# A change to a kernel

A Trainium2 kernel in Tile for eight cores. Each change is traced through the code before it is run; then its result is given, and at the end why.

## The inputs

From the reference program:

~~~python
D_MODEL = 1024
BATCH = 1
SEQ = 512
DEPTH = 2
GRID_W = 64
CTX_LEN = 256
N_MIXERS = 2
EPS = 1e-6
D_RNN = D_MODEL
RG_BLOCKS = 8
RG_BW = D_RNN // RG_BLOCKS
CONV_W = 4
LRU_C = 8.0
HEAD_DIM = 128
N_HEADS = D_MODEL // HEAD_DIM
N_KV = 2
GROUPS = N_HEADS // N_KV
Q_BLOCK = 128
ROPE_THETA = 10000.0
ROPE_AXIS_DIM = HEAD_DIM // 2
ROPE_NFREQ = ROPE_AXIS_DIM // 2
D_FF = 2816
N_EXPERTS = 8
TOP_K = 2
D_FF_EXPERT = 3584
MOE_BLOCK = 128
N_A = (DEPTH + 1) // 2
N_B = DEPTH // 2
N_DENSE = (DEPTH + 1) // 2
N_MOE = DEPTH // 2
kernel_name = "hybrid_rglru_gqa_moe_diffusion_block"
~~~

The reference program's inputs, by name, type and shape, before any split over the cores:

~~~text
x: bfloat16 [1, 512, 1024]
c: bfloat16 [1, 1024]
ctx: bfloat16 [1, 256, 1024]
c_ctx: bfloat16 [1024]
ada_w: bfloat16 [2, 1024, 6144]
ada_b: bfloat16 [2, 6144]
norm1_g: bfloat16 [2, 1024]
norm2_g: bfloat16 [2, 1024]
rg_w_in: bfloat16 [1, 1024, 2048]
rg_conv_w: bfloat16 [1, 4, 1024]
rg_conv_b: bfloat16 [1, 1024]
rg_w_a: bfloat16 [1, 2, 8, 128, 128]
rg_b_a: bfloat16 [1, 2, 1024]
rg_w_i: bfloat16 [1, 2, 8, 128, 128]
rg_b_i: bfloat16 [1, 2, 1024]
rg_lam: bfloat16 [1, 2, 1024]
rg_w_out: bfloat16 [1, 1024, 1024]
attn_w_qkv: bfloat16 [1, 1024, 1536]
attn_q_g: bfloat16 [1, 128]
attn_k_g: bfloat16 [1, 128]
attn_w_o: bfloat16 [1, 1024, 1024]
ffn_w1: bfloat16 [1, 1024, 2816]
ffn_w3: bfloat16 [1, 1024, 2816]
ffn_w2: bfloat16 [1, 2816, 1024]
moe_router: bfloat16 [1, 1024, 8]
moe_w1: bfloat16 [1, 8, 1024, 3584]
moe_w3: bfloat16 [1, 8, 1024, 3584]
moe_w2: bfloat16 [1, 8, 3584, 1024]
final_g: bfloat16 [1024]
~~~

## The kernel

This version passes the check below. Parts that the changes do not touch are left out, as marked.

~~~python
import ml_dtypes
import numpy as np
import concourse.bass as bass
import concourse.tile as tile
from concourse import mybir
BF = mybir.dt.bfloat16
F16 = mybir.dt.float16
F32 = mybir.dt.float32
I32 = mybir.dt.int32
AF = mybir.ActivationFunctionType
OP = mybir.AluOpType
AX = mybir.AxisListType
G8 = [list(range(8))]
EIGHT = ("core_a", "core_b", "hbm")
EPS = 1e-6
PREFETCH_DEPTH = 3
def input_shard_spec():
    return {
        "c": (None, EIGHT),
        "c_ctx": (EIGHT,),
        "ada_w": (None, EIGHT, None),
        "rg_conv_w": (None, None, EIGHT),
# ... lines 23 to 64 left out
_TAP = None
def kernel(tc, ins, outs):
    nc = tc.nc
    ins = {k: v[tuple(slice(None) for _ in v.shape)] for k, v in ins.items()}
    out = outs[0][:, :, :]
    V, S, T, P, Y = nc.vector, nc.scalar, nc.tensor, nc.gpsimd, nc.sync
# ... lines 71 to 75 left out
    def XS():
        st = ExitStack()
        stacks.append(st)
        return st
    es = ExitStack()
    def pool(name, bufs=1, stack=None, **kw):
        return (stack or es).enter_context(tc.tile_pool(name=name, bufs=bufs, reuse_waits="tile", **kw))
# ... lines 83 to 107 left out
    ET = mybir.EngineType
    NLE, GELU, SILU = "natural_log_exp_and_others", "gelu_apprx_tanh_and_others", "silu_and_others"
    S.preload_act_table_set(NLE)
    wq = []
    def wload(dst, src):
        i = Y.dma_start(out=dst, in_=src)
        ins_ = i.ins
        if len(wq) >= PREFETCH_DEPTH:
            tc.add_manual_dep(
                ins_, wq[-PREFETCH_DEPTH].name,
                mybir.DependencyInfo(mybir.DependencyClass.Sync, mybir.DependencyReason.DATA),
                reason="weight stream depth",
            )
        wq.append(ins_)
    try:
# ... lines 123 to 125 left out
        iof = res.tile([128, 1024], F16, name="iof")
        P.iota(iof[:], pattern=[[1, 1024]], base=0, channel_multiplier=0, allow_small_or_imprecise_dtypes=True)
        if _TAP:
            tapp = pool("tapp")
            tapb = tapp.tile([128, 768], F32, name="tapb")
            tapb2 = tapp.tile([128, 1536], BF, name="tapb2")
        w13p = pool("w13p")
# ... lines 133 to 138 left out
        cc = cst.tile([128, 2], BF, name="cc")
        Y.dma_start(out=cc[:, 0:1], in_=ins["c"].rearrange("o p -> p o"))
        S.dma_start(out=cc[:, 1:2], in_=ins["c_ctx"].rearrange("(p o) -> p o", o=1))
        adaV = rgp.tile([128, 8192], BF, name="adaV", tag="V")
        adaA, adaB = adaV[:, 0:2048], adaV[:, 2048:6144]
        Y.dma_start(out=adaA, in_=ins["ada_w"][0, :, 0:2048])
        sh = cst.tile([128, 3 * 128 + 24], BF, name="sh")
        Y.dma_start(out=sh[:], in_=t_shared[:, :])
        ident, rot, upper = sh[:, 0:128], sh[:, 128:256], sh[:, 256:384]
        tokc, ecol = sh[:, 384:392].rearrange("p (c q) -> p c q", c=4), sh[:, 392:408].rearrange("p (e c) -> p e c", e=4)
        prow = cst.tile([128, 2, 128], BF, name="prow")
        V.memset(prow[:], 0.0)
        xin = rgp.tile([128, 6, 1024], BF, name="xin", tag="X")
# ... lines 152 to 156 left out
        win = rgp.tile([128, 8, 2, 128], BF, name="win", tag="W")
        ones = cst.tile([128, 128], BF, name="ones")
        V.memset(ones[:], 1.0)
        epsc = cst.tile([128, 3], F32, name="epsc")
# ... lines 161 to 163 left out
        epsc = cst.tile([128, 3], F32, name="epsc")
# ... lines 165 to 171 left out
        th = cst.tile([128, 2], F32, name="th")
        sil = cst.tile([128, 4], F32, name="sil")
# ... lines 174 to 178 left out
        silb = cst.tile([128, 4], BF, name="silb")
# ... lines 180 to 182 left out
        def allgather(dst, src, pat):
            with tc.collective(replica_groups=G8, shared_outs=[dst], sems=1) as ccx:
                (recv,) = ccx.sems
                inc = ccx.remote_dma_broadcast_einops(dst, src, remote_sem=recv, repeat=pat)
                ccx.wait_inc(recv, inc, acquire=[dst])
        def alltoall(dst, src, pat):
            with tc.collective(replica_groups=G8, shared_outs=[dst], sems=1) as ccx:
                (recv,) = ccx.sems
                inc = ccx.remote_dma_broadcast_einops(dst, src, remote_sem=recv, rearrange=pat)
                ccx.wait_inc(recv, inc, acquire=[dst])
        def ada_cols(src, n, dst):
            pt = ps0.tile([128, 48, 4], F32, name="adaps", tag="adaps")
            for j in range(n):
                T.matmul(pt[:, j, :], lhsT=src[:, j * 128 : (j + 1) * 128], rhs=silb[:], start=True, stop=True)
            V.tensor_copy(dst, pt[:, 0:n, 0:2])
            return V.tensor_tensor(dst, in0=dst, in1=pt[:, 0:n, 2:4], op=OP.add)
        pa = act.tile([128, 16, 2], F32, name="pa")
        pa_done = ada_cols(adaA, 16, pa[:])
        modA = cst.tile([128, 16, 2], F32, name="modA")
        ga = act.tile([128, 8, 16, 2], F32, name="ga")
        allgather(ga[:], pa[:], "R p j c -> S p R j c")
        for h in range(2):
# ... lines 205 to 208 left out
            tc.add_manual_dep(wi.ins, pa_done.ins.name, mybir.DependencyInfo(mybir.DependencyClass.Sync, mybir.DependencyReason.DATA), reason="behind the first partial modulation")
# ... lines 210 to 218 left out
        wgate = rgp.tile([128, 4, 128], BF, name="wgate")
        Y.dma_start(out=wgate[:, 0:2, :], in_=ins["rg_w_a"][0].rearrange("d o c f -> c (d o) f"))
        Y.dma_start(out=wgate[:, 2:4, :], in_=ins["rg_w_i"][0].rearrange("d o c f -> c (d o) f"))
        xown = act.tile([96, 1024], BF, name="xown")
        Y.dma_start(out=xown[0:64, :], in_=ins["x"][0][bass.ds(pid * 64, 64), :])
        Y.dma_start(out=xown[64:96, :], in_=ins["ctx"][0][bass.ds(pid * 32, 32), :])
        core = cst.tile([128, 200], F32, name="core")
# ... lines 226 to 229 left out
        adaC = rgp.tile([128, 6144], BF, name="adaC", tag="Z")
        for q in range(6):
            wload(adaC[:, q * 1024 : (q + 1) * 1024], ins["ada_w"][1, :, q * 1024 : (q + 1) * 1024])
        pcol = cst.tile([128, 2, 128], F32, name="pcol")
        def param_cols(q):
            pt = ps0.tile([128, 128], BF, name="ptp", tag="adaps")
            T.transpose(pt[:], prow[:, q, :], ident)
            V.tensor_copy(pcol[:, q, :], pt[:])
# ... lines 238 to 244 left out
        ss = act.tile([128, 6], F32, name="ss")
        rstd = act.tile([128, 6], F32, name="rstd")
        hT = rgp.tile([128, 8, 768], BF, name="hT", tag="Y")
        junk = rgp.tile([128, 2, 1024], BF, name="junk", tag="junk")
        A1 = cst.tile([128, 8, 2], F32, name="A1")
        def x_stats(q):
            for t in (2 * q, 2 * q + 1):
                if t % 2 and q < 2:
                    V.scalar_tensor_tensor(junk[:, 1, :], in0=xin[:, t, :], scalar=1.0, in1=xin[:, t, :], op0=OP.mult, op1=OP.mult, accum_out=ss[:, t : t + 1])
                else:
                    S.activation(junk[:, 0, :], xin[:, t, :], AF.Square, accum_out=ss[:, t : t + 1])
            p2 = slice(2 * q, 2 * q + 2)
            S.activation(rstd[:, p2], ss[:, p2], AF.Ln, scale=1.0 / 1024, bias=epsc[:, 0:1])
            S.activation(rstd[:, p2], rstd[:, p2], AF.Exp, scale=-0.5)
        xtps = {}
        rsb = rgp.tile([128, 768], F32, name="rsb", tag="rsb")
        def x_transpose(q):
            pts = [psx.tile([128, 4, 256], BF, name=f"xtp{h}", tag=f"xtp{h}") for h in range(2)]
            for h in range(2):
                for t in (2 * q, 2 * q + 1):
                    for k in range(4 * h, 4 * h + 4):
                        T.transpose(pts[h][:, k % 4, (t % 2) * 128 : (t % 2) * 128 + 128], xin[:, t, k * 128 : (k + 1) * 128], ident)
            xtps[q] = pts
        def x_evict(q):
            V.tensor_copy(hT[:, 0:4, q * 256 : (q + 1) * 256], xtps[q][0][:])
            S.copy(hT[:, 4:8, q * 256 : (q + 1) * 256], xtps[q][1][:])
        def x_rstd(q):
            dg = rgp.tile([128, 2, 128], BF, name="dg", tag="dg", bufs=2)
            pt = ps0.tile([128, 256], F32, name="prs", tag="adaps")
            for i in range(2):
                V.tensor_scalar(dg[:, i, :], in0=ident, scalar1=rstd[:, 2 * q + i : 2 * q + i + 1], scalar2=None, op0=OP.mult)
            T.matmul(pt[:], lhsT=ones[:], rhs=dg[:].rearrange("p a b -> p (a b)"), start=True, stop=True)
            S.copy(rsb[:, q * 256 : (q + 1) * 256], pt[:])
        psB = XS()
        ps1 = pool("ps1", bufs=1, stack=psB, space=bass.MemoryType.PSUM)
        xbp = rgp.tile([128, 774], BF, name="xbp")
        P.memset(xbp[:], 0.0)
        gel = rgp.tile([128, 768], BF, name="gel")
        pgb = ps1.tile([128, 1024], F32, name="pgb")
        winm_ = attw.tile([128, 2, 8, 2, 128], BF, name="winm", tag="wqkv")
        winm = [winm_[:, c] for c in range(2)]
        bia = act.tile([128, 2, 2], F32, name="bia")
        def w_modulate(c):
            for k in range(8):
                if k % 2 and c == 0:
                    S.activation(winm[c][:, k], win[:, k], AF.Copy, scale=A1[:, k, c : c + 1])
                else:
                    V.tensor_scalar(winm[c][:, k], in0=win[:, k], scalar1=A1[:, k, c : c + 1], scalar2=None, op0=OP.mult)
        shb = act.tile([128, 8, 4], BF, name="shb")
        shl = act.tile([128, 8, 2], F32, name="shl")
        def shift_split():
            V.tensor_copy(shb[:, :, 0:2], modA[:, 0:8, :])
            V.tensor_tensor(shl[:], in0=modA[:, 0:8, :], in1=shb[:, :, 0:2], op=OP.subtract)
            V.tensor_copy(shb[:, :, 2:4], shl[:])
        def shift_bias():
            pt = ps0.tile([128, 2, 4], F32, name="pbi", tag="adaps")
            for h in range(2):
                for k in range(8):
                    T.matmul(pt[:, h, :], lhsT=win[:, k, h, :], rhs=shb[:, k, :], start=(k == 0), stop=(k == 7))
            V.tensor_copy(bia[:], pt[:, :, 0:2])
            V.tensor_tensor(bia[:], in0=bia[:], in1=pt[:, :, 2:4], op=OP.add)
        def w_in(q):
            w = winm[1 if q == 0 else 0]
            c = 1 if q == 0 else 0
            ts = slice(q * 256, (q + 1) * 256)
            px = ps1.tile([128, 512], F32, name="px", tag="px")
            for k in range(8):
                T.matmul(px[:, 0:256], lhsT=w[:, k, 0, :], rhs=hT[:, k, ts], start=(k == 0), stop=(k == 7))
            if q == 2:
                x_rstd(2)
            for k in range(8):
                T.matmul(pgb[:, 256 + q * 256 : 512 + q * 256], lhsT=w[:, k, 1, :], rhs=hT[:, k, ts], start=(k == 0), stop=(k == 7))
            return px
        def x_in(q, px):
            c = 1 if q == 0 else 0
            ts = slice(q * 256, (q + 1) * 256)
            o = (2, 261, 517)[q]
            V.tensor_tensor(xbp[:, o : o + 256], in0=px[:, 0:256], in1=rsb[:, ts], op=OP.mult)
            V.tensor_scalar(xbp[:, o : o + 256], in0=xbp[:, o : o + 256], scalar1=bia[:, 0, c : c + 1], scalar2=None, op0=OP.add)
        gins = []
        def gate_in(q):
            ts = slice(q * 256, (q + 1) * 256)
            c = 1 if q == 0 else 0
            if q == 0:
                gins.append(rgp.tile([128, 768], F32, name="gin", tag="junk"))
            gin = gins[0]
            V.tensor_tensor(gin[:, ts], in0=pgb[:, 256 + q * 256 : 512 + q * 256], in1=rsb[:, ts], op=OP.mult)
            S.activation(gel[:, ts], gin[:, ts], AF.Gelu_apprx_tanh, bias=bia[:, 1, c : c + 1])
        def warm(n, src, bank):
            for _ in range(n):
                T.matmul(bank, lhsT=ident, rhs=src, start=True, stop=True)
# ... lines 336 to 347 left out
        pd = ps1.tile([128, 512], F32, name="pd", tag="px")
        warm(4, xin[:, 1, 0:512], pd[:])
        shift_split()
        w_modulate(1)
# ... lines 352 to 361 left out
        dgw = rgp.tile([128, 4, 128], BF, name="dgw")
# ... lines 363 to 366 left out
        hb = cst.tile([128, 4], F32, name="hb")
        V.tensor_scalar(hb[:], in0=pcol[:, 1, 13:17], scalar1=0.5, scalar2=None, op0=OP.mult)
        nl = cst.tile([128, 2, 2], F32, name="nl")
# ... lines 370 to 375 left out
        xcb = rgp.tile([128, 768], BF, name="xcb")
        psW = XS()
        psw = pool("psw", bufs=2, stack=psW, side="right", space=bass.MemoryType.PSUM)
        for s0, n, o in ((0, 256, 0), (256, 512, 259)):
            pt = psw.tile([128, 1024], F32, name="pt", tag="pt")
# ... lines 381 to 390 left out
        spn = cst.tile([128, 2, 2], F32, name="spn")
# ... lines 392 to 396 left out
        pb = act.tile([128, 80, 2], F32, name="pb")
        for d in range(2):
            if d == 1:
                ada_cols(adaB, 32, pb[:, 0:32, :])
            gtl = rgp.tile([128, 4, 768], F32, name=f"gt{d}", tag="XY"[d])
            gts.append(gtl)
            for g in range(2):
                pt = psw.tile([128, 1024], F32, name="pt", tag="pt")
# ... lines 405 to 410 left out
        gb = rgp.tile([128, 8, 80, 2], F32, name="gb", tag="Z")
        allgather(gb[:], pb[:], "R p j c -> S p R j c")
        modB = cst.tile([128, 80, 2], F32, name="modB")
# ... lines 414 to 420 left out
        def cols3(name, src):
            t = cst.tile([128, 8, 3], F32, name=name)
            P.tensor_copy(t[:, :, 0:2], src[:, :, 0:1].to_broadcast([128, 8, 2]))
            P.tensor_copy(t[:, :, 2:3], src[:, :, 1:2])
            return t[:].rearrange("p k g -> p (k g)").unsqueeze(2).to_broadcast([128, 24, 32])
        def cols1(src):
            return src[:, :, 0:1].to_broadcast([128, 8, 64])
        def scaled(name, sc, g):
            t = cst.tile([128, 8, 2], F32, name=name)
            P.tensor_scalar(t[:], in0=sc, scalar1=1.0, scalar2=32.0, op0=OP.add, op1=OP.mult)
            P.tensor_tensor(t[:], in0=t[:], in1=g.unsqueeze(2).to_broadcast([128, 8, 2]), op=OP.mult)
            return t
# ... lines 433 to 442 left out
        fin2 = cst.tile([128, 8, 1], F32, name="fin2")
        P.tensor_scalar(fin2[:], in0=fing.unsqueeze(2), scalar1=32.0, scalar2=None, op0=OP.mult)
        F4 = cols1(fin2[:])
        wout = rgp.tile([128, 8, 1024], BF, name="wout", tag="V")
        for q in range(8):
            wload(wout[:, q, :], ins["rg_w_out"][0][q * 128 : (q + 1) * 128, :])
        fw1 = ffw.tile([128, 8, 352], BF, name="fw1")
        fw3 = ffw.tile([128, 8, 352], BF, name="fw3")
        fw2 = ffw.tile([128, 3, 1024], BF, name="fw2")
# ... lines 452 to 457 left out
        wqkv = attw.tile([128, 8, 1536], BF, name="wqkv", tag="wqkv")
        for q in range(8):
            wload(wqkv[:, q, :], ins["attn_w_qkv"][0][q * 128 : (q + 1) * 128, :])
        rt = cst.tile([128, 8, 8], BF, name="rt")
        wload(rt[:], ins["moe_router"][0].rearrange("(k p) e -> p k e", p=128))
        def wload13(pl, e, tag=None):
            t = pl.tile([128, 2, 8, 896], BF, name=f"w13_{e}", tag=tag or f"w13_{e}")
            for k in range(8):
                for q, nm in ((0, "moe_w1"), (1, "moe_w3")):
                    wload(t[:, q, k, :], ins[nm][0, e][k * 128 : (k + 1) * 128, :])
            return t
# ... lines 469 to 474 left out
        def decay(d):
            S.activation(aa[d], tr[d], AF.Exp, scale=spn[:, 0, d : d + 1], bias=spn[:, 0, d : d + 1])
        def decay2(d):
            S.activation(hh[d], tr[d], AF.Exp, scale=spn[:, 1, d : d + 1], bias=spn[:, 1, d : d + 1])
            S.activation(tr2[d], hh[d], AF.Ln, scale=-0.99999994, bias=1.0)
            S.activation(tr2[d], tr2[d], AF.Exp, scale=0.5)
# ... lines 481 to 493 left out
        ysd = rgp.tile([128, 8, 96], BF, name="ysd")
# ... lines 495 to 499 left out
        yr = rgp.tile([128, 8, 96], BF, name="yr")
        alltoall(yr[:], ysd[:], "R p S t -> S p R t")
        def grp(ap, n):
            return ap if n == 64 else ap.rearrange("p k (g t) -> p (k g) t", g=3)
        xT = res.tile([128, 8, 96], F32, name="xT")
        pt = psw.tile([128, 8, 96], BF, name="xto", tag="pt")
# ... lines 506 to 511 left out
        class Norm:
            def __init__(self, n, A, B, pp, wk, eng=P, tag="pss"):
                self.eng = eng
                self.n, self.A, self.B = n, A, B
                self.sq = wk.tile([128, 8, n], BF, name="sq", tag="sq")
                self.xa = wk.tile([128, 8, n], F32, name="xa", tag="xa")
                self.rs = wk.tile([128, n], F32, name="rs", tag="rs")
                self.pss = pp.tile([128, n], F32, name="pss", tag=tag)
            def cols(self, t, a, b):
                return t[:, a:b] if self.n == 64 else t[:, 3 * a : 3 * b]
            def part(self, a, b, xt):
                n = self.n
                S.activation(self.sq[:, a:b], xt, AF.Square)
                self.eng.tensor_tensor(grp(self.xa[:, a:b], n), in0=grp(xt, n), in1=self.cols(self.A, a, b), op=OP.mult)
            def sums(self, a, b):
                for k in range(a, b):
                    T.matmul(self.pss[:], lhsT=ones[:], rhs=self.sq[:, k, :], start=(k == 0), stop=(k == 7))
            def rstd(self):
                S.activation(self.rs[:], self.pss[:], AF.Ln, bias=epsc[:, 1:2])
                S.activation(self.rs[:], self.rs[:], AF.Exp, scale=-0.5)
            def out(self, a, b, dst):
                n = self.n
                rsb = self.rs[:].unsqueeze(1).to_broadcast([128, b - a, n])
                if self.B is None:
                    V.tensor_tensor(dst, in0=self.xa[:, a:b], in1=rsb, op=OP.mult)
                else:
                    V.tensor_tensor(self.xa[:, a:b], in0=self.xa[:, a:b], in1=rsb, op=OP.mult)
                    V.tensor_tensor(grp(dst, n), in0=grp(self.xa[:, a:b], n), in1=self.cols(self.B, a, b), op=OP.add)
# ... lines 540 to 542 left out
        wrm = ps2.tile([128, 512], F32, name="wrm")
        warm(16, ysd[:, :, 64:96], wrm[:, 0:256])
        for hb_ in range(2):
            pt = ps2.tile([128, 4, 96], F32, name=f"po{hb_}")
# ... lines 547 to 550 left out
            tm = act.tile([128, 4, 96], F32, name="tm", tag="tm", bufs=2)
# ... lines 552 to 560 left out
        h2s = [act.tile([128, 2, 96], BF, name=f"h2_{h}") for h in range(4)]
        hall_ = rgp.tile([128, 4, 8, 2, 96], BF, name="hall", tag="X")
# ... lines 563 to 572 left out
        hid = rgp.tile([128, 3, 768], BF, name="hid", tag="W")
        YP = ((0, 4), (4, 6), (6, 8))
        yfs = [rgp.tile([128, 8, b - a, 96], BF, name=f"yfs{a}", tag=t)[:] for (a, b), t in zip(YP, ("Y", "junk", "rsb"))]
        yfr_ = rgp.tile([128, 8 * 768], BF, name="yfr", tag="Z")
        yfr = [yfr_[:, a * 768 : b * 768].rearrange("p (r j t) -> p r j t", r=8, j=b - a) for a, b in YP]
        MS = ((0, 128), (128, 128), (256, 96))
        wrm = ps3.tile([128, 512], F32, name="py", tag="py0")
        warm(12, wout[:, 0, 0:512], wrm[:])
        for hf in range(2):
            pts = {}
            for kh in range(4):
                for mi, (m0, mn) in enumerate(MS):
                    for wi_, w in enumerate((fw1, fw3)):
                        if kh == 0:
                            pts[mi, wi_] = ps3.tile([128, 4, 96], F32, name=f"f{mi}{wi_}", tag=f"f{mi}{wi_}")
                        for k in range(2 * kh, 2 * kh + 2):
                            T.matmul(pts[mi, wi_][0:mn], lhsT=w[:, k, m0 : m0 + mn], rhs=hall[kh][:, hf * 4 : hf * 4 + 4, k - 2 * kh, :], start=(k == 0), stop=(k == 7))
                    if kh == 3:
                        sa = act.tile([128, 4, 96], F32, name="sa", tag="sa", bufs=2)
                        S.activation(sa[0:mn], pts[mi, 0][0:mn], AF.Silu)
                        V.tensor_tensor(hid[0:mn, mi, hf * 384 : (hf + 1) * 384].rearrange("p (s t) -> p s t", s=4), in0=sa[0:mn], in1=pts[mi, 1][0:mn], op=OP.mult)
        PT = ("py0", "py1", "f00", "f01", "f10", "f11", "f20", "f21")
        def ffn_out(pi):
            a, b = YP[pi]
            for j in range(a, b):
                for hf in range(2):
                    pt = ps3.tile([128, 4, 96], F32, name="py", tag=PT[(2 * j + hf) % 8])
                    for mi, (m0, mn) in enumerate(MS):
                        T.matmul(pt[:], lhsT=fw2[0:mn, mi, j * 128 : (j + 1) * 128], rhs=hid[0:mn, mi, hf * 384 : (hf + 1) * 384], start=(mi == 0), stop=(mi == 2))
                    if hf:
                        S.copy(yfs[pi][:, hf * 4 : hf * 4 + 4, j - a, :], pt[:])
                    else:
                        V.tensor_copy(yfs[pi][:, hf * 4 : hf * 4 + 4, j - a, :], pt[:])
# ... lines 606 to 617 left out
        wrm = ps4.tile([128, 512], F32, name="wrm")
        for pi, (a, b) in enumerate(YP):
            pt = ps4.tile([128, b - a, 96], F32, name=f"pf{pi}")
            for r in range(8):
                T.matmul(pt[:], lhsT=ident, rhs=yfr[pi][:, r], start=(r == 0), stop=(r == 7))
            tm = act.tile([128, 4, 96], F32, name="tm", tag="tm", bufs=2)
# ... lines 624 to 626 left out
            if pi:
                nrm.sums(*YP[pi - 1])
                warm(2, wqkv[:, 0, 0:512], wrm[:])
        nrm.sums(6, 8)
        warm(6, wqkv[:, 0, 0:512], wrm[:])
        nrm.rstd()
        tap("x2T", xT[:])
        h3 = act.tile([128, 8, 96], BF, name="h3")
# ... lines 635 to 642 left out
        wo = act.tile([128, 8, 1024], BF, name="wo")
# ... lines 644 to 648 left out
        pqs = [ps6.tile([128, 4, 64], F32, name=f"pq{h}", tag=f"b{h}") for h in range(2)]
        pkv = ps6.tile([128, 2, 512], F32, name="pkv", tag="pS", bufs=2)
        pk = pkv[:, 0, 0:192].rearrange("p (g t) -> p g t", g=2)
        pv = ps6.tile([96, 256], F32, name="pv", tag="b2")[:]
        pkr = ps6.tile([128, 2, 512], F32, name="pkr", tag="pS", bufs=2)
        kkp = [pkr[:, 0, 192 * i : 192 * i + 192].rearrange("p (g t) -> p g t", g=2) for i in range(2)]
        zer = act.tile([128, 512], BF, name="zer")
        V.memset(zer[:], 0.0)
        gq = cst.tile([128, 2], F32, name="gq")
        V.tensor_copy(gq[:, 0:1], pcol[:, 1, 19:20])
        V.tensor_scalar(gq[:, 1:2], in0=pcol[:, 1, 20:21], scalar1=float(128 ** 0.5), scalar2=None, op0=OP.mult)
        class QK:
            def __init__(self, pt, nh, n, gcol, dst, nm):
                self.pt, self.nh, self.n, self.gcol, self.dst, self.nm = pt, nh, n, gcol, dst, nm
                mk = lambda nme, dt: act.tile([128, nh, n], dt, name=nme + nm)
                self.sq, self.rs, self.qn, self.qnb = mk("sq", BF), mk("rs", F32), mk("qn", F32), mk("qnb", BF)
                if nm == "k":
                    self.pss, self.pr = kkp
                else:
                    pss = ps6.tile([128, nh, n], F32, name="pss" + nm, tag="b2")
                    pr = ps6.tile([128, nh, n], F32, name="pr" + nm, tag="b3")
                    self.pss, self.pr = pss[:], pr[:]
            def square(self):
                S.activation(self.sq[:], self.pt, AF.Square)
                T.matmul(self.pss, lhsT=ones[:], rhs=self.sq[:], start=True, stop=True)
            def normed(self):
                S.activation(self.rs[:], self.pss[:], AF.Ln, bias=epsc[:, 2:3])
                S.activation(self.rs[:], self.rs[:], AF.Exp, scale=-0.5)
                V.scalar_tensor_tensor(self.qn[:], in0=self.pt, scalar=self.gcol, in1=self.rs[:], op0=OP.mult, op1=OP.mult)
                V.tensor_copy(self.qnb[:], self.qn[:])
                T.matmul(self.pr, lhsT=rot, rhs=self.qnb[:], start=True, stop=True)
            def cosine(self):
                nh, n = self.nh, self.n
                V.tensor_tensor(self.qn[:], in0=self.qn[:], in1=cosT[:, 0:n].unsqueeze(1).to_broadcast([128, nh, n]), op=OP.mult)
            def rope(self):
                nh, n = self.nh, self.n
                V.tensor_tensor(self.rs[:], in0=self.pr, in1=sinT[:, 0:n].unsqueeze(1).to_broadcast([128, nh, n]), op=OP.mult)
                V.tensor_tensor(self.dst, in0=self.qn[:], in1=self.rs[:], op=OP.add)
        ksb = act.tile([128, 2, 96], BF, name="ksb")
        qsb = act.tile([128, 8, 64], BF, name="qsb")
        vsb = act.tile([96, 256], BF, name="vsb")
        kall = act.tile([128, 8, 2, 96], BF, name="kall")
        vall = act.tile([96, 8, 256], BF, name="vall")
        kk = QK(pk, 2, 96, gq[:, 1:2], ksb[:], "k")
        qq = [QK(pqs[h][:], 4, 64, gq[:, 0:1], qsb[:, 4 * h : 4 * h + 4, :], f"q{h}") for h in range(2)]
        def proj_q(h):
            for k in range(8):
                T.matmul(pqs[h // 4][:, h % 4, :], lhsT=wqkv[:, k, h * 128 : (h + 1) * 128], rhs=h3[:, k, 0:64], start=(k == 0), stop=(k == 7))
# ... lines 697 to 717 left out
        oT = act.tile([128, 8, 64], BF, name="oT")
        pSs, pps = {}, {}
        qq[0].normed()
        qq[1].square()
        warm(4, wqkv[:, 0, 0:512], pkr[:, 1, :])
        qq[0].cosine()
        qq[0].rope()
        def scores(gi):
            pS = ps6.tile([128, 2, 512], F32, name="pS", tag="pS", bufs=2)
            for hf in range(2):
                T.matmul(pS[:, hf, 0:384], lhsT=qsb[:, 2 * gi : 2 * gi + 2, :], rhs=kall[:, hf * 4 : hf * 4 + 4, gi // 2, :], start=True, stop=True)
            pSs[gi] = pS
        def softmax(gi):
            pS = pSs[gi]
            mx = act.tile([128, 1], F32, name="mx", tag="mx", bufs=2)
            V.tensor_reduce(mx[:], in_=pS[:, :, 0:384], axis=AX.XY, op=OP.max, negate=True)
            pp_ = act.tile([128, 2, 384], BF, name="pp_", tag="pp_", bufs=2)
            sm = act.tile([128, 1], F32, name="sm", tag="sm", bufs=2)
            S.activation(pp_[:], pS[:, :, 0:384], AF.Exp, bias=mx[:], accum_out=sm[:])
            pps[gi] = (pp_, sm)
        def normalize(gi):
            pp_, sm = pps[gi]
            V.reciprocal(sm[:], sm[:])
            V.tensor_scalar(pp_[:], in0=pp_[:], scalar1=sm[:], scalar2=None, op0=OP.mult)
        pTs = {}
        def transp(gi):
            ppf = pps[gi][0][:].rearrange("p a b -> p (a b)")
            pT = ps6.tile([96, 8, 128], BF, name="pT", tag="b2" if gi < 2 else "pS", bufs=1 if gi < 2 else 2)
            for r in range(8):
                T.transpose(pT[:, r, :], ppf[:, r * 96 : (r + 1) * 96], ident)
            ptT = act.tile([96, 8, 128], BF, name="ptT", tag="ptT", bufs=2)
            (S.copy if gi == 2 else V.tensor_copy)(ptT[:], pT[:])
            pTs[gi] = ptT
        def pv_(gi):
            g = gi // 2
            for r in range(8):
                T.matmul(po[:, gi, :], lhsT=vall[:, r, g * 128 : (g + 1) * 128], rhs=pTs[gi][:, r, :], start=(r == 0), stop=(r == 7))
            V.tensor_copy(oT[:, 2 * gi : 2 * gi + 2, :].rearrange("p h t -> p (h t)"), po[:, gi, :])
        def w_o(gi):
            for j in range(8):
                for h in (2 * gi, 2 * gi + 1):
                    T.matmul(pw[:, j, :], lhsT=wo[:, h, j * 128 : (j + 1) * 128], rhs=oT[:, h, :], start=False, stop=(h == 7 and j == 7))
# ... lines 760 to 766 left out
        po = ps6.tile([128, 4, 128], F32, name="po", tag="b3")
        pw = ps6.tile([128, 8, 64], F32, name="pw", tag="b0")
        T.matmul(pw[:].rearrange("p a b -> p (a b)"), lhsT=ident, rhs=zer[:], start=True, stop=False)
        fil = ps6.tile([128, 512], F32, name="fil", tag="b1")
        warm(6, wqkv[:, 0, 0:512], fil[:])
        normalize(0)
        scores(2)
        softmax(2)
        warm(2, wqkv[:, 0, 0:512], fil[:])
        transp(0)
        normalize(1)
        scores(3)
        softmax(3)
        warm(3, wqkv[:, 0, 0:512], fil[:])
        transp(1)
        pv_(0)
        normalize(2)
        warm(3, wqkv[:, 0, 0:512], fil[:])
        transp(2)
        pv_(1)
# ... lines 787 to 795 left out
        x3 = res.tile([128, 8, 64], F32, name="x3")
        tm3 = act.tile([128, 8, 64], F32, name="tm3")
# ... lines 798 to 803 left out
        wrm = ps6.tile([128, 2, 512], F32, name="wrm", tag="pS", bufs=2)
        wsrc = w13[0][:, 0, 0, 0:512]
        warm(3, wsrc, wrm[:, 0])
        nrm.sums(0, 4)
        warm(1, wsrc, wrm[:, 0])
        nrm.sums(4, 8)
        warm(6, wsrc, wrm[:, 0])
        nrm.rstd()
        tap("x3", x3[:])
        h4 = act.tile([128, 8, 64], F32, name="h4")
        h4b = act.tile([128, 8, 64], BF, name="h4b")
        h4t = [act.tile([64, 512], BF, name=f"h4t{h}") for h in range(2)]
        rtf = cst.tile([128, 8, 8], F32, name="rtf")
        V.tensor_copy(rtf[:], rt[:])
        pl = ps6.tile([64, 8], F32, name="pl", tag="b3")
# ... lines 819 to 826 left out
        for h in range(2):
            pt = ps6.tile([64, 4, 128], BF, name=f"ph4_{h}", tag="pS", bufs=2)
# ... lines 829 to 831 left out
        lg = res.tile([64, 8], F32, name="lg")
        V.tensor_copy(lg[:], pl[:])
        m8 = res.tile([64, 8], F32, name="m8")
        V.max(m8[:], lg[:])
        i8 = res.tile([64, 8], mybir.dt.uint32, name="i8")
        V.max_index(i8[:], m8[:], lg[:])
        gt = res.tile([64, 1], F32, name="gt")
# ... lines 839 to 843 left out
        tk = res.tile([64, 4], F32, name="tk")
# ... lines 845 to 850 left out
        h4a = [moep.tile([128, 4, 512], BF, name=f"h4a{h}") for h in range(2)]
        wrm = ps6.tile([128, 2, 512], F32, name="wrm", tag="pS", bufs=2)
        warm(7, wsrc, wrm[:, 0])
        tka = res.tile([128, 4, 4], F32, name="tka")
        with tc.collective(replica_groups=G8, shared_outs=[tka[:], h4a[0][:], h4a[1][:]], sems=3) as ccx:
# ... lines 856 to 863 left out
        def wload2(q, t):
            w2[q] = t
            for e in range(4):
                wload(t[:, e * 7 : e * 7 + 7, :], ins["moe_w2"][0, e].rearrange("(m p) d -> p m d", p=128)[:, :, q * 256 : (q + 1) * 256])
        w2a = mwk.tile([128, 28, 256], BF, name="w2a")
        wload2(0, w2a[:])
        sab = []
        for q in range(2):
            t = mwk.tile([128, 2, 512], BF, name=f"sab{q}", tag=f"sab{q}")
            P.memset(t[:], 0.0)
            sab.append(t)
        sidx = res.tile([128, 8], F32, name="sidx")
        P.iota(sidx[:], pattern=[[128, 8]], base=0, channel_multiplier=1, allow_small_or_imprecise_dtypes=True)
        yjs = []
        for q in range(2):
            yjs.append([])
            for h in range(2):
                t = mwk.tile([128, 768], BF, name=f"yj{q}{h}", tag=f"yj{q}{h}")
# ... lines 882 to 885 left out
        ps10 = pool("ps10", bufs=1, stack=psK, space=bass.MemoryType.PSUM)
        acc = []
        for q in range(4):
            t = psacc.tile([128, 512], F32, name=f"acc{q}")
            S.activation(t[:].rearrange("p (a b) -> p a b", a=4), ones[:].unsqueeze(1).to_broadcast([128, 4, 128]), AF.Copy, scale=0.0)
            acc.append(t)
        loc = res.tile([128, 4, 2], F32, name="loc")
        V.tensor_scalar(loc[:], in0=tka[:, :, 0:2], scalar1=ebase, scalar2=None, op0=OP.subtract)
        M12 = res.tile([128, 2, 4, 4], BF, name="M12")
        for q in range(2):
            V.tensor_tensor(M12[:, q], in0=ecol, in1=loc[:, :, q].unsqueeze(1).to_broadcast([128, 4, 4]), op=OP.is_equal)
        M = res.tile([128, 16], BF, name="M")
        V.tensor_tensor(M[:], in0=M12[:, 0].rearrange("p e c -> p (e c)"), in1=M12[:, 1].rearrange("p e c -> p (e c)"), op=OP.add)
        pgs = [ps10.tile([128, 512], F32, name=f"pg{q}") for q in range(2)]
        pc = ps10.tile([128, 2, 16], F32, name="pc")
        ptib = ps10.tile([128, 512], F32, name="ptib")
        pti = ptib[:, 0:160].rearrange("p (c q f) -> p c q f", c=4, q=8)
        for i, w_ in ((1, ones[:]), (0, upper)):
            for q in range(2):
                T.matmul(pc[:, i, :], lhsT=w_, rhs=M12[:, q].rearrange("p e c -> p (e c)"), start=(q == 0), stop=(q == 1))
        for q in range(4):
            warm(1, w13[0][:, 0, 0, 0:512], pgs[q % 2][:])
        pcs = res.tile([128, 2, 16], F32, name="pcs")
        V.tensor_copy(pcs[:], pc[:])
        blk = pcs[:].rearrange("p q (b c) -> p q b c", c=2)
        rf = res.tile([128, 12], F32, name="rf")
        ri = res.tile([1, 16], I32, name="ri")
# ... lines 913 to 916 left out
        prel = res.tile([128, 16], F32, name="prel")
# ... lines 918 to 921 left out
        def more_counts():
            V.tensor_scalar(ri[:, 12:16], in0=rfh[0:1, :, 0], scalar1=0.0, scalar2=256.0, op0=OP.max, op1=OP.min)
# ... lines 924 to 926 left out
        ri2 = res.tile([1, 22], I32, name="ri2")
        len2 = res.tile([128, 2, 8], F32, name="len2")
        pfx = [res.tile([128, 2, 8], F32, name=f"pfx{i}") for i in range(3)]
        exc2 = res.tile([128, 2, 8], F32, name="exc2")
        rg2 = res.tile([128, 16], F32, name="rg2")
        pos2 = res.tile([128, 16], F32, name="pos2")
        def scatter_order():
            def by_half(ap):
                return ap.rearrange("p (e h c) -> p e h c", e=4, h=2)
            def from_half(t):
                return t[:].rearrange("p h (e c) -> p e h c", e=4)
# ... lines 938 to 960 left out
        def registers(en, src, lo, hi, vmin, vmax):
            _, vals = nc.values_load_multi_w_load_instructions(src[0:1, lo:hi], engines=[ets[en]], min_val=vmin, max_val=vmax, skip_runtime_bounds_check_because="clamped to these bounds when the table is written")
            return list(vals)
        def set_shapes(en, ids, vals):
            for col, nreg in zip(ids, vals):
                sr = engs[en].shape_register(col)
                engs[en].move_shape([sr], [[(1, nreg)]])
                regs[en, col] = sr
        def load_counts(en, lo=0, hi=4):
            set_shapes(en, range(lo, hi), registers(en, ri, 8 + lo, 8 + hi, 1, 512))
        def load_parts(lo, hi):
            set_shapes("T", range(16 + lo, 16 + hi), registers("T", ri, lo, hi, 1, 256))
        def load_cuts(en, lo, hi):
            for e in range(lo, hi):
                set_shapes(en, (16 + e,), registers(en, ri, 2 * e, 2 * e + 1, 1, 256))
            for e, v in enumerate(registers(en, ri, 12 + lo, 12 + hi, 0, 256)):
                regs[en, lo + e, "h"] = v
        def load_chunk(i):
            lo = i if i < 6 else i + 10
            set_shapes("T", range(4 + i, 6 + i), registers("T", ri2, lo, lo + 2, 1, 256 if i < 6 else 128))
        def load_starts(en, h):
            for e, v in enumerate(registers(en, ri2, 6 + 3 * h, 9 + 3 * h, 0, 512)):
                regs[en, e + 1, "o"] = v
        def shaped(en, ap, col):
            return ap.shape_from_register(regs[en, col])
        def dyn(en, ap, e):
            return shaped(en, ap, e)
        def at(en, e):
            return bass.ds(regs[en, e, "o"], 256) if e else slice(0, 256)
        def sel_rows(e, eng, sel=None, cs=range(4)):
            if sel is None:
                sel = mwk.tile([128, 4, 256], BF, name="sel", tag="sel", bufs=2)
            for c in cs:
                eng.tensor_scalar(sel[:, c, :], in0=iof[:, 1:257], scalar1=prel[:, 4 * e + c : 4 * e + c + 1], scalar2=None, op0=OP.is_equal)
            return sel
# ... lines 996 to 1004 left out
        pz = res.tile([128, 2, 4], F32, name="pz")
        pt4 = res.tile([128, 2, 4, 4], F32, name="pt4")
        tv = res.tile([128, 4, 5], BF, name="tv")
        es_ = res.tile([128, 8], F32, name="es_")
        est = res.tile([128, 8], F32, name="est")
        pt2h = res.tile([128, 2, 2, 4], F32, name="pt2h")
        def slot_tables():
            for q in range(2):
                P.tensor_tensor(pt4[:, q], in0=M12[:, q], in1=pos2[:].rearrange("p (e c) -> p e c", e=4), op=OP.mult)
            P.tensor_tensor(pt2h[:], in0=pt4[:, :, 0:2], in1=pt4[:, :, 2:4], op=OP.add)
            P.tensor_tensor(pz[:], in0=pt2h[:, :, 0], in1=pt2h[:, :, 1], op=OP.add)
            P.tensor_scalar(pz[:], in0=pz[:], scalar1=-1.0, scalar2=None, op0=OP.add)
        def slot_experts():
            for h in range(2):
                sl = slice(4 * h, 4 * h + 4)
                P.tensor_scalar(es_[:, sl], in0=sidx[:, sl], scalar1=exc2[:, h, 2:3], scalar2=None, op0=OP.is_ge)
                for e in (2, 3):
                    P.tensor_scalar(est[:, sl], in0=sidx[:, sl], scalar1=exc2[:, h, 2 * e : 2 * e + 1], scalar2=None, op0=OP.is_ge)
                    P.tensor_tensor(es_[:, sl], in0=es_[:, sl], in1=est[:, sl], op=OP.add)
            P.tensor_copy(tv[:, :, 0:2], tokc)
            P.tensor_copy(tv[:, :, 2:3], loc[:, :, 0:1])
            P.tensor_copy(tv[:, :, 3:5], tka[:, :, 2:4])
        hidm = mwk.tile([128, 28, 512], BF, name="hidm", tag="hidm")
        selg = mwk.tile([128, 8, 256], BF, name="selg")
        def scatter_ids(c):
            sb = mwk.tile([128, 1024], BF, name="selab", tag="selab", bufs=4)
            s2 = mwk.tile([128, 1024], BF, name="selb", tag="selb")
            P.tensor_scalar(sb[:], in0=iof[:], scalar1=pz[:, 0, c : c + 1], scalar2=None, op0=OP.is_equal)
            P.tensor_scalar(s2[:], in0=iof[:], scalar1=pz[:, 1, c : c + 1], scalar2=None, op0=OP.is_equal)
            P.tensor_tensor(sb[:], in0=sb[:], in1=s2[:], op=OP.add)
            return sb
        def scatter_ids_v(c, step, sb):
            if step == 0:
                sb = mwk.tile([128, 1024], BF, name="selab", tag="selab", bufs=4)
                V.tensor_scalar(sb[:], in0=iof[:], scalar1=pz[:, 0, c : c + 1], scalar2=None, op0=OP.is_equal)
            else:
                sl = slice(512 * step - 512, 512 * step)
                V.scalar_tensor_tensor(sb[:, sl], in0=iof[:, sl], scalar=pz[:, 1, c : c + 1], in1=sb[:, sl], op0=OP.is_equal, op1=OP.add)
            return sb
        def scatter_sums(c, sb):
            for q in range(8):
                T.matmul(pti[:, c, q, :], lhsT=sb[:, q * 128 : (q + 1) * 128], rhs=tv[:, c, :], start=True, stop=True)
        def scatter_rows():
            tis = res.tile([128, 8, 5], F32, name="tis")
            V.tensor_reduce(tis[:], in_=pti.rearrange("p c q f -> p q f c"), axis=AX.X, op=OP.add)
            V.tensor_tensor(tis[:, :, 0:1], in0=tis[:, :, 0:1], in1=tis[:, :, 1:2], op=OP.add)
            V.tensor_tensor(es_[:], in0=es_[:], in1=tis[:, :, 2], op=OP.is_equal)
            gsl = res.tile([128, 8], F32, name="gsl")
            V.tensor_tensor(gsl[:], in0=tis[:, :, 3], in1=tis[:, :, 4], op=OP.subtract)
            V.tensor_tensor(gsl[:], in0=gsl[:], in1=es_[:], op=OP.mult)
            V.tensor_tensor(gsl[:], in0=gsl[:], in1=tis[:, :, 4], op=OP.add)
            return tis, gsl
        def scatter_row(q):
            V.tensor_scalar(selg[:, q, :], in0=iof[:, 256 * (q // 4) : 256 * (q // 4) + 256], scalar1=tis[:, q, 0:1], scalar2=gsl[:, q : q + 1], op0=OP.is_equal, op1=OP.mult)
        xgs = []
        def gather(e, ks, banks):
            if len(xgs) == e:
                xgs.append([mwk.tile([128, 4, 512], BF, name=f"xg{i}", tag=f"xg{i}", bufs=2) for i in range(2)])
            for k in ks:
                pt = banks[k % len(banks)]
                for h in range(2):
                    sh_ = 16 + 2 * e + h
                    for c in (2 * h, 2 * h + 1):
                        T.matmul(shaped("T", pt[:, 256 * h : 256 * h + 256], sh_), lhsT=h4a[k // 4][:, c, (k % 4) * 128 : (k % 4) * 128 + 128], rhs=shaped("T", sels[e][:, c, :], sh_), start=(c % 2 == 0), stop=(c % 2 == 1))
                xg = xgs[e][k % 2][:, k // 2]
                en, cp = ("V", V.tensor_copy) if k % 2 and not e else ("S", lambda o, i: S.activation(o, i, AF.Copy))
                cp(shaped(en, xg[:, 0:256], 16 + e), shaped(en, pt[:, 0:256], 16 + e))
                cp(xg[:, bass.ds(regs[en, e, "h"], 256)], pt[:, 256:512])
        warm(2, wsrc, ptib[:])
        gather(0, range(6), pgs + acc)
        load_counts("T", 0, 1)
        gather(0, (6,), pgs)
        load_parts(2, 4)
        gather(0, (7,), pgs)
        load_cuts("S", 1, 4)
        load_counts("S", 1, 4)
        load_counts("V", 0, 4)
        warm(4, wsrc, ptib[:])
        sels.append(sel_rows(1, V))
        slot_tables()
        sbs = [scatter_ids(0), scatter_ids(1)]
        slot_experts()
        sbv = {}
        for e in range(4):
            for m in range(7):
                ma, mb = acc[2 * (m % 2)], acc[2 * (m % 2) + 1]
                for pt, q in ((ma, 0), (mb, 1)):
                    for k in range(8):
                        T.matmul(dyn("T", pt[:], e), lhsT=w13[e][:, q, k, m * 128 : (m + 1) * 128], rhs=dyn("T", xgs[e][k % 2][:, k // 2], e), start=(k == 0), stop=(k == 7))
                sa, sb = sab[m % 2][:, 0, :], sab[m % 2][:, 1, :]
                S.activation(dyn("S", sa, e), dyn("S", ma[:], e), AF.Silu)
                V.tensor_copy(dyn("V", sb, e), dyn("V", mb[:], e))
                V.tensor_tensor(hidm[:, e * 7 + m, :], in0=sa, in1=sb, op=OP.mult)
                if e < 3 and m == 2:
                    load_counts("T", e + 1, e + 2)
                if e < 2 and m == 5:
                    load_parts(2 * e + 4, 2 * e + 6)
                if e == 2 and m > 3:
                    load_chunk(2 * (m - 4))
                if e == 3 and m < 3:
                    load_chunk(6 + 2 * m)
                if e == 3 and m == 3:
                    load_starts("S", 1)
                    load_starts("V", 0)
                if e < 3:
                    gather(e + 1, ((0, 1), (2, 3), (4,), (5,), (6,), (7,), ())[m], pgs)
                if e < 2 and m in (4, 5):
                    if m == 4:
                        sels.append(sel_rows(e + 2, V, cs=(0, 1)))
                    else:
                        sel_rows(e + 2, V, sels[-1], cs=(2, 3))
                if e == 2 and m < 6:
                    sbv[2 + m // 3] = scatter_ids_v(2 + m // 3, m % 3, sbv.get(2 + m // 3))
                if e == 3 and m == 1:
                    for c, sb_ in enumerate(sbs + [sbv[2], sbv[3]]):
                        scatter_sums(c, sb_)
                    tis, gsl = scatter_rows()
                if e == 3 and m > 1:
                    scatter_row(m - 2)
            if e == 0:
                w13.append(wload13(w13p, 3, "w13_0"))
            if e == 1:
                w2b = w13p.tile([128, 2, 28, 256], BF, name="w2b", tag="w13_1")
                wload2(1, w2b[:, 0])
                wload2(2, w2b[:, 1])
            if e == 2:
                w2c = w2p.tile([128, 2, 28, 256], BF, name="w2c", tag="w13_2")
                wload2(3, w2c[:, 0])
        for q in range(5, 8):
            scatter_row(q)
        S.preload_act_table_set(NLE)
        psK.close()
        psK = XS()
        ps10 = pool("ps12", bufs=1, stack=psK, space=bass.MemoryType.PSUM)
        pys = acc
        ge_t = mwk.tile([128, 8, 64], F32, name="ge_t", tag="selb")
        sqf = mwk.tile([128, 8, 64], BF, name="sqf")
        xaf = mwk.tile([128, 8, 64], BF, name="xaf")
        pssf = ps10.tile([64, 1], F32, name="pssf")
        oall = mwk.tile([128, 4, 4, 256], BF, name="oall", tag="w2a")
        rall = mwk.tile([128, 4, 4], F32, name="rall")
        orow = [mwk.tile([64, 256], BF, name=f"orow{q}", tag=t, bufs=b) for q, (t, b) in enumerate((("sab0", 1), ("sab1", 1), ("sel", 2), ("xg1", 2)))]
        ysls, ymss, ymrs = {}, {}, {}
        def stage2(j):
            q, jj = j // 2, j % 2
            for e in range(4):
                for m in range(7):
                    T.matmul(dyn("T", pys[e][:], e), lhsT=w2[q][:, e * 7 + m, jj * 128 : (jj + 1) * 128], rhs=dyn("T", hidm[:, e * 7 + m, :], e), start=(m == 0), stop=(m == 6))
                V.tensor_copy(yjs[jj][0][:, at("V", e)], pys[e][:, 0:256])
                S.copy(yjs[jj][1][:, at("S", e)], pys[e][:, bass.ds(regs["S", e, "h"], 256)])
        pt2 = ps10.tile([128, 8, 128], BF, name="mt")
        def turn(j):
            for c in range(8):
                o, i_ = pt2[:, c, :], ident
                if j and c % 4:
                    o, i_ = shaped("T", o, 9 + 3 * (c // 4) + c % 4), shaped("T", i_, 9 + 3 * (c // 4) + c % 4)
                T.matmul(o, lhsT=yjs[j % 2][c // 4][:, (c % 4) * 128 : (c % 4) * 128 + 128], rhs=i_, start=True, stop=True, is_transpose=True)
            ysl = mwk.tile([128, 8, 128], BF, name="ysl", tag="selab", bufs=4)
            if j == 7:
                V.tensor_copy(ysl[:, 0:4], pt2[:, 0:4])
                S.copy(ysl[:, 4:8], pt2[:, 4:8])
            else:
                V.tensor_copy(ysl[:], pt2[:])
            ysls[j] = ysl
        def scatter(j):
            q, jj = j // 2, j % 2
            if jj == 0:
                ymss[q] = mwk.tile([128, 8, 2, 64], BF, name="yms", tag="yms", bufs=2)
            pt = acc[0] if j == 7 else ps10.tile([128, 512], F32, name="sc", tag="sc")
            for h in range(2):
                dst = pt[:, 256 * h : 256 * h + 256]
                for c in range(4):
                    if c:
                        T.matmul(shaped("T", dst, 3 + 3 * h + c), lhsT=ysls[j][:, 4 * h + c, :], rhs=shaped("T", selg[:, 4 * h + c, :], 3 + 3 * h + c), start=False, stop=(c == 3))
                    else:
                        T.matmul(dst, lhsT=ysls[j][:, 4 * h, :], rhs=selg[:, 4 * h, :], start=True, stop=False)
            src = pt[:].rearrange("p (c s t) -> p s c t", c=4, s=8)
            dst = ymss[q][:, :, jj, :].rearrange("p s (c t) -> p s c t", c=4)
            if not jj:
                S.copy(dst, src)
                return
            if j == 7:
                V.tensor_copy(dst[:, 0:4], src[:, 0:4])
                S.copy(dst[:, 4:8], src[:, 4:8])
            else:
                V.tensor_copy(dst, src)
            ymrs[q] = mwk.tile([128, 8, 2, 64], BF, name="ymr", tag="ymr", bufs=2)
            outs_ = [ymrs[q][:]] + ([oall[:, q - 2]] if q >= 2 else [])
            with tc.collective(replica_groups=G8, shared_outs=outs_, sems=len(outs_)) as ccx:
                incs = [ccx.remote_dma_broadcast_einops(ymrs[q][:], ymss[q][:], remote_sem=ccx.sems[0], rearrange="R p S j t -> S p R j t")]
                if q >= 2:
                    incs.append(bcast_rows(ccx, ccx.sems[1], q - 2))
                for sem, n_, o in zip(ccx.sems, incs, outs_):
                    ccx.wait_inc(sem, n_, acquire=[o])
        def bcast_rows(ccx, sem, q):
            return ccx.remote_dma_broadcast_einops(oall[:, q], orow[q][:], remote_sem=sem, repeat="R (p c) f -> S (R p) c f", sizes={"c": 4})
        def finish(q):
            pt = ps10.tile([128, 2, 64], F32, name="pfin", tag="pfin")
            for r in range(8):
                T.matmul(pt[:], lhsT=ident, rhs=ymrs[q][:, r, :, :], start=(r == 0), stop=(r == 7))
            sl = slice(2 * q, 2 * q + 2)
            V.tensor_tensor(ge_t[:, sl, :], in0=pt[:], in1=G4[:, sl, :], op=OP.mult)
            V.tensor_tensor(x3[:, sl, :], in0=x3[:, sl, :], in1=ge_t[:, sl, :], op=OP.add)
            S.activation(sqf[:, sl], x3[:, sl], AF.Square)
            V.tensor_tensor(xaf[:, sl], in0=x3[:, sl], in1=F4[:, sl], op=OP.mult)
            pend.append(q)
        pend = []
        rst = mwk.tile([64, 4], F32, name="rst")
        V.memset(rst[:], 0.0)
        def sums():
            while pend:
                q = pend.pop(0)
                for k in (2 * q, 2 * q + 1):
                    T.matmul(pssf[:], lhsT=sqf[:, k, :], rhs=ones[:, 0:1], start=(k == 0), stop=(k == 7))
                pot = ps10.tile([64, 2, 128], BF, name="pot", tag="pfin")
                for k in range(2):
                    T.transpose(pot[:, k, :], xaf[:, 2 * q + k, :], ident)
                pot = pot[:].rearrange("p a b -> p (a b)")
                if q == 3:
                    S.activation(rst[:, 0:1], pssf[:], AF.Ln, bias=epsc[0:64, 1:2])
                    S.activation(rst[:, 0:1], rst[:, 0:1], AF.Exp, scale=-0.5)
                    V.tensor_scalar(orow[q][:], in0=pot, scalar1=rst[:, 0:1], scalar2=None, op0=OP.mult)
                else:
                    S.copy(orow[q][:], pot)
        stage2(0)
        stage2(1)
        turn(0)
        for j in range(8):
            if j < 6:
                stage2(j + 2)
            if j < 7:
                turn(j + 1)
            sums()
            scatter(j)
            if j >= 3 and j % 2:
                finish(j // 2 - 1)
        sums()
        finish(3)
        sums()
        ofin = [mwk.tile([128, 768], BF, name=f"ofin{c}", tag=t, bufs=b) for c, (t, b) in enumerate((("hidm", 1), ("xg0", 2), ("selab", 4), ("selab", 4)))]
        rows = out[0].rearrange("(p c) d -> p c d", c=4)
        with tc.collective(replica_groups=G8, shared_outs=[oall[:, 2], rall[:], oall[:, 3]], sems=3) as ccx:
            s0, s1, s2 = ccx.sems
            i0 = bcast_rows(ccx, s0, 2)
            i1 = ccx.remote_dma_broadcast_einops(rall[:], rst[:], remote_sem=s1, repeat="R (p c) e -> S (R p) c e", sizes={"c": 4})
            i2 = bcast_rows(ccx, s2, 3)
            ccx.wait_inc(s0, i0, acquire=[oall[:, 2]])
            ccx.wait_inc(s1, i1, acquire=[rall[:]])
            ccx.wait_inc(s2, i2, acquire=[oall[:, 3]])
        psK.close()
        for c in range(4):
            src, dst = oall[:, 0:3, c, :], ofin[c][:].rearrange("p (q f) -> p q f", q=3)
            if c == 3:
                S.activation(dst, src, AF.Copy, scale=rall[:, c, 0:1])
            else:
                V.tensor_scalar(dst, in0=src, scalar1=rall[:, c, 0:1], scalar2=None, op0=OP.mult)
        for c in (0, 3, None, 1, 2):
            if c is None:
                Y.dma_start(out=rows[:, :, 768:1024], in_=oall[:, 3])
            else:
                Y.dma_start(out=rows[:, c, 0:768], in_=ofin[c][:])
    except Tapped:
        for st in reversed(stacks):
            st.close()
    es.close()
~~~

## The check

Each version is built for the chip and then run in the instruction-level simulator with its race detector on. The run must end, and the outputs must be finite and agree with the reference within bounds. A version can fail by a data race, a semaphore race, a deadlock, NaN or inf, wrong values, a read of memory that it has not written, or a refusal by the build. The simulator fills memory that was never written with NaN and refuses most reads of bytes that still belong to an earlier tile. Tile gives a tile its slot at its first write; tiles of one tag take their slots in the order in which the code first writes them, while other ready work may be reordered; a deadlock over slots is found when the kernel is built.

## Change 1, to the kernel above

~~~diff
--- before.py
+++ after.py
@@ -1072,14 +1072,16 @@
                 cp(xg[:, bass.ds(regs[en, e, "h"], 256)], pt[:, 256:512])
         warm(2, wsrc, ptib[:])
         gather(0, range(6), pgs + acc)
+        warm(3, wsrc, ptib[:])
         load_counts("T", 0, 1)
         gather(0, (6,), pgs)
+        warm(2, wsrc, ptib[:])
         load_parts(2, 4)
         gather(0, (7,), pgs)
         load_cuts("S", 1, 4)
         load_counts("S", 1, 4)
         load_counts("V", 0, 4)
-        warm(4, wsrc, ptib[:])
+        warm(2, wsrc, ptib[:])
         sels.append(sel_rows(1, V))
         slot_tables()
         sbs = [scatter_ids(0), scatter_ids(1)]
@@ -1130,8 +1132,6 @@
             if e == 2:
                 w2c = w2p.tile([128, 2, 28, 256], BF, name="w2c", tag="w13_2")
                 wload2(3, w2c[:, 0])
-        for q in range(5, 8):
-            scatter_row(q)
         S.preload_act_table_set(NLE)
         psK.close()
         psK = XS()
@@ -1228,6 +1228,8 @@
                     S.copy(orow[q][:], pot)
         stage2(0)
         stage2(1)
+        for q in range(5, 8):
+            scatter_row(q)
         turn(0)
         for j in range(8):
             if j < 6:
@@ -1235,6 +1237,8 @@
             if j < 7:
                 turn(j + 1)
             sums()
+            if j == 7:
+                warm(2, sh[:, 0:384], acc[3][:, 0:384])
             scatter(j)
             if j >= 3 and j % 2:
                 finish(j // 2 - 1)
~~~

### Trace

1. The hunks, in order.
   - Two matmul bursts, `warm(3, wsrc, ptib[:])` and `warm(2, wsrc, ptib[:])`, are added between the gathers. The later `warm(4, ...)` becomes `warm(2, ...)`. They touch PSUM tile `ptib` and read `w13[0]`.
   - The loop `scatter_row(q)` for q = 5, 6, 7 leaves its place before `psK.close()` and goes after `stage2(1)`. It writes `selg` and reads `iof`, `tis`, `gsl`.
   - At j == 7, `warm(2, sh[:, 0:384], acc[3][:, 0:384])` is added. It writes PSUM tile `acc[3]` and reads `sh`.

2. Warms on `ptib`: can they damage data that is read later? `ptib` is `[128, 512]` F32, 2048 bytes, one bank. Its only printed data use is `pti`, columns 0:160. `scatter_sums` writes these at e == 3, m == 1 with `start=True, stop=True`, for c = 0..3, q = 0..7, five columns each: 4·8·5 = 160. Every column `tensor_reduce` reads is rewritten after the last warm. The Trainium skill's PSUM page says that such a start clears bits over the bank and not data, so the 32 single-matmul groups keep each other's values. The warms come earlier on TensorE, whose matmuls complete in program order.

3. Do the warms disturb the gather? `gather(0, range(6), pgs + acc)` uses six tiles, `pgs[0..1]` and `acc[0..3]`. Then k = 6 takes `pgs[0]` and k = 7 takes `pgs[1]`. None is `ptib`, and each gather group closes at c % 2 == 1 before `gather` returns. No open accumulation shares the warm's bank. Warm operands are static, so the shape registers set by `load_counts` and `load_parts` are untouched.

4. Is `wsrc` still the old tile? `wsrc = w13[0][:, 0, 0, 0:512]`. Its slot passes on only at `w13.append(wload13(w13p, 3, "w13_0"))`, after expert 0. All three warms precede the expert loop, and the new load must wait for the old tile's readers, which now include them. The moving operand is 128 partitions by 512 columns of bf16, with output of one bank, which is legal.

5. Moved `scatter_row`: are its inputs alive? For q = 5 it reads `iof[:, 256:512]`, `tis[:, 5, 0:1]`, `gsl[:, 5:6]`. `tis` and `gsl` are `res` tiles in SBUF, each requested once; `iof` is also in `res`. `psK.close()` ends PSUM pool `ps10`, holding `ptib`, but its values were already reduced into `tis`. The kernel-level names `tis, gsl` are not rebound in between. `es_` is consumed within `scatter_rows`.

6. Are rows 5..7 of `selg` written before the first read? The m loop at e == 3 gives `scatter_row(m - 2)` for m = 2..6, rows 0..4. The moved loop gives 5, 6, 7. The first reader is `scatter(0)`, at h = 1: `selg[:, 4 * h + c, :]`, rows 4..7. It is issued after `turn(0)` and `turn(1)`, hence after the moved loop. `stage2` and `turn` do not read `selg`. All eight rows precede it in the code, and Tile adds the VectorE-to-TensorE wait.

7. Can the move produce a cycle? VectorE gets the copies of `stage2(0)` and `stage2(1)`, then three `tensor_scalar`s, then the copy of `turn(0)`. The stage-2 copies need matmuls over `w2` and `hidm`, not `selg`. `selg` has its own tag, with its slot taken at row 0. No tile first write is reordered by the move: `ysl` of `turn(0)` still waits on `selab` readers in `scatter_sums`, long issued. The changed leftover value of kernel variable `q` has no visible reader: the `orow` comprehension and each function bind their own.

8. The warm at j == 7: is `acc[3]` still needed? `pys = acc`, and `stage2(j + 2)` last runs at j = 5, as `stage2(7)`. Its e = 3 group ends with m == 6. VectorE reads columns 0:256 and ScalarE a 256-column window at a register offset bounded 0..256. Those reads were issued two trips earlier, and Tile makes the overwriting matmul wait for them; same-bank accesses of two engines are serialized. Nothing printed reads `acc[3]` after. `scatter(7)` takes `acc[0]`, another one-bank tile; `pssf`, whose sum is still open, is also its own tile.

9. Are the warm's operands legal and written? `sh` has 3·128 + 24 = 408 columns of bf16, loaded whole by `Y.dma_start(out=sh[:], in_=t_shared[:, :])`. Columns 0:384 hold `ident`, `rot`, `upper`. The output is 384 F32, 1536 bytes, within the bank. No printed line rebinds `sh` (`sh_` inside `gather` is another name). The contents come from `_const_tables`, left out, but the result is discarded.

10. Weighing: no fault was found. The riskiest new access is the overwrite of `acc[3]`; `if j < 6: stage2(j + 2)` closes it, since the last use precedes it and its readers are tracked. The moved rows are closed by their place before `scatter(0)`. The forecast is a pass.

Verdict before the run: it passes the check (chance of passing: 95 in 100).

### Result

The version passed the check.

## Why change 1 passed

A near version deadlocked:

~~~text
concourse.bass_interp.DeadlockException: Deadlock detected!
Tile w13_3_2209 (needed by I-2210, InstDMACopy from kernel.py::113) is waiting for a slot of tag 'w13_0' of pool 'w13p' (bufs=1); all of that tag's slots are held by w13_0_656.
If the tiles on a line above must be live at the same time, raise bufs= for their tag or give some of them another tag.
Core 0, ins I-2211, InstDMACopy from kernel.py::113 deadlocked waiting for instruction I-2210, InstDMACopy from kernel.py::113 to start in instruction I-2211
Core 0, ins I-2212, InstDMACopy from kernel.py::113 deadlocked waiting for instruction I-2211, InstDMACopy from kernel.py::113 to start in instruction I-2212
[cut]
~~~

From that version to this one:

~~~diff
--- before.py
+++ after.py
@@ -1239,5 +1239,5 @@
             sums()
             if j == 7:
-                warm(2, wsrc, acc[3][:])
+                warm(2, sh[:, 0:384], acc[3][:, 0:384])
             scatter(j)
             if j >= 3 and j % 2:
~~~

The place most likely to break is the operand of the new burst at j == 7, and `warm(2, sh[:, 0:384], acc[3][:, 0:384])` keeps it right. `sh` is requested once, is loaded once by `Y.dma_start(out=sh[:], in_=t_shared[:, :])`, and no printed later tile takes its place, so the late read holds up nothing.

The near version read `wsrc` there, which is `w13[0][:, 0, 0, 0:512]`. Tag `w13_0` has one slot, and `w13.append(wload13(w13p, 3, "w13_0"))` after expert 0 needs it for `w13_3`. A tile releases its slot only after all its accessors, so a read at j == 7 keeps the old tile live. That read comes after `stage2`, whose input `hidm` includes expert 3's hidden rows, computed from `w13[3]`: the load waits for the read and the read follows work that needs the load. The message reports the slot side of this and does not name the reader: `w13_3_2209` is waiting for a slot of `w13_0`, all held by `w13_0_656`, and I-2210 never starts.

The three bursts on `wsrc` that the change adds or shortens stand before the expert loop, as do the older ones, and so finish before the hand-over. The rule comes from the message and from Tile's release per tile.

On a chip. No chip run of this version is shown, and a pass in the simulator leaves that open.

The trace in hindsight. The forecast was right. Steps 4 and 9 together decided it: step 4 saw that the slot passes on at `wload13(w13p, 3, "w13_0")` and that the three changed bursts on `wsrc` precede the expert loop; step 9 showed that the late burst reads `sh`, written whole beforehand. The trace did not say that `wsrc` at j == 7 would have locked the slot; step 10 named the `acc[3]` overwrite as the riskiest access instead. The pass settles the doubts about the moved `scatter_row` rows and that overwrite in the simulator. Step 9 noted the left-out contents of `sh` without resting on them. The recounts agree: 160 columns, 408 columns, 1536 bytes.

To carry over. When a warm-up matmul is added late, check whether its operand's tile shares a one-slot tag with a tile loaded earlier in the code that the intervening work needs; a read after that hand-over that has to follow that work deadlocks the build.
